# A change to a kernel

A Trainium2 kernel in raw Bass. Each change is traced through the code before it is run; then its result is given, and at the end why.

## The inputs

From the reference program:

~~~python
D_MODEL = 1024
BATCH = 1
SEQ = 512
DEPTH = 1
PLE_DIM = 256
MLA_HEADS = 4
QK_NOPE_DIM = 128
QK_ROPE_DIM = 64
QK_HEAD_DIM = QK_NOPE_DIM + QK_ROPE_DIM
V_HEAD_DIM = 128
Q_LORA_RANK = 256
KV_LORA_RANK = 128
ROPE_THETA = 10000.0
MLA_WIDTH = MLA_HEADS * V_HEAD_DIM
Q_BLOCK = 128
MLSTM_HEADS = 4
MLSTM_HEAD_DIM = 128
MLSTM_WIDTH = MLSTM_HEADS * MLSTM_HEAD_DIM
CONV_WIDTH = 4
CHUNK = 64
D_MIX = MLA_WIDTH + MLSTM_WIDTH
IN_SIZES = (Q_LORA_RANK, KV_LORA_RANK, QK_ROPE_DIM, MLSTM_WIDTH, MLSTM_WIDTH, MLSTM_WIDTH, MLSTM_WIDTH, MLSTM_HEADS, MLSTM_HEADS)
D_IN = sum(IN_SIZES)
D_FF = ((8 * D_MODEL + 3 * 256 - 1) // (3 * 256)) * 256
EPS = 1e-6
DIFF_HEADS = 4
DIFF_HEAD_DIM = 64
DIFF_WIDTH = DIFF_HEADS * 2 * DIFF_HEAD_DIM
FOX_HEADS = 8
FOX_HEAD_DIM = 64
FOX_WIDTH = FOX_HEADS * FOX_HEAD_DIM
MIX_WIDTH = DIFF_WIDTH + FOX_WIDTH
IN_COLS = 3 * DIFF_WIDTH + 3 * FOX_WIDTH + FOX_HEADS
D_FF_2 = 4 * D_MODEL
N_BUCKETS = 32
MAX_DISTANCE = 128
NEG = -1e30
def setup_inputs(seed=0):
    out = dict(first_inputs(seed))
    for name, value in second_inputs(seed + 1).items():
        if name != "x":
            out[name + "_2"] = value
    return out
def setup_inputs(seed=0):
    import zlib
    import numpy as np
    out = dict(_drawn_inputs(seed))
    spreads = {}
    factors = {'q_norm': 4.841,
     'kv_norm': 2.756,
     'conv_b': 14.835,
     'gate_bias_i': 200.0,
     'b_f_2': 48.032,
     'lam_q1_2': 200.0,
     'lam_k1_2': 4.229,
     'lam_q2_2': 120.336,
     'lam_k2_2': 21.592,
     'subln_g_2': 2.743,
     'mlstm_norm': 5.226}
    for name, (base, spread) in spreads.items():
        noise = np.random.default_rng([zlib.crc32(name.encode()), seed]).standard_normal(out[name].shape)
        drawn = base * np.exp(spread * noise) if base else spread * noise
        out[name] = __import__('jax').numpy.asarray(drawn.astype(out[name].dtype))
    for name, factor in factors.items():
        out[name] = (out[name] * factor).astype(out[name].dtype)
    return out
~~~

## The kernel

This version passes the check below. Parts that the changes do not touch are left out, as marked.

~~~python
import math
from contextlib import ExitStack
import numpy as np
import concourse.bass as bass
from concourse import mybir
F32 = mybir.dt.float32
F32R = mybir.dt.float32r
I32 = mybir.dt.int32
ALU = mybir.AluOpType
ACT = mybir.ActivationFunctionType
AXIS_X = mybir.AxisListType.X
P = 128
S = 512
ST = S // P
D = 1024
KD = D // P
# ... lines 17 to 19 left out
ML_H, ML_D, ML_W, TAPS = 4, 128, 512, 4
# ... lines 21 to 42 left out
SLAB = 8
PHASES = [("mv", 4), ("gates1", 1), ("mq", 4), ("mk", 4), ("mo0", 1), ("mo1", 1), ("mo2", 1), ("mo3", 1),
          ("cq0", 1), ("cq1", 1), ("ckv", 1), ("kpe", 1), ("uqpe", 1), ("ukv", 1),
          ("uq", 1), ("out1", KD), ("glu", 2 * KF1), ("down1", 3 * KD), ("proj", 2), ("ple", KD),
          ("dv", 4), ("dq0", 1), ("dk0", 1), ("dq1", 1), ("dk1", 1), ("dq2", 1), ("dk2", 1), ("dq3", 1), ("dk3", 1),
          ("fq0", 1), ("fk0", 1), ("fq1", 1), ("fk1", 1), ("gates2", 1), ("fv", 4),
          ("fq2", 1), ("fk2", 1), ("fq3", 1), ("fk3", 1), ("out2", KD),
          ("up_0", HALF2), ("down_0", 2 * KD), ("up_1", HALF2), ("down_1", 2 * KD)]
GROUP = 4
SLAB0, NSLABS = {}, 0
for _name, _n in PHASES:
    SLAB0[_name] = NSLABS
# ... lines 55 to 72 left out
    _add += _a
ADDS = {name: a for name, _, a in NORMS}
SPLITS = ([f"mv{t}" for t in range(ST)] + [f"mq{h}" for h in range(4)] + [f"mk{h}" for h in range(4)] + ["r"]
          + ["cq0", "cq1", "ckv", "kpe0", "kpe1", "qpe0", "qpe1"] + [f"v{t}" for t in range(ST)]
          + [f"kn{h}" for h in range(4)] + [f"qn{h}" for h in range(4)] + ["p0", "p1"]
          + [f"dv{t}" for t in range(ST)] + ["dq0", "dk0"] + [f"bias{h}" for h in range(4)]
          + ["dq1", "dk1", "dq2", "dk2", "dq3", "dk3", "fq0", "fk0", "fq1", "fk1"]
          + ["ncum"] + [f"fv{t}" for t in range(ST)] + ["fq2", "fk2", "fq3", "fk3"])
SPLIT_NO = {name: n for n, name in enumerate(SPLITS)}
ATTN = ["ml", "mla", "df", "fx"]
HEADS = {"ml": ML_H, "mla": MLA_H, "df": DF_H, "fx": FX_H}
PER_UNIT = {"ml": (2, 1), "mla": (1, 1), "df": (2, 2), "fx": (1, 1)}
# ... lines 85 to 91 stand in the diff
_s = _e = _u = _h = 0
for _name in ATTN:
    SCORE0[_name], EXP0[_name], UNIT0[_name], HEAD0[_name] = _s, _e, _u, _h
    _s += HEADS[_name] * ST * PER_UNIT[_name][0]
    _e += HEADS[_name] * ST * PER_UNIT[_name][1]
    _u += HEADS[_name] * ST
    _h += HEADS[_name]
NEXP = _e
LAG_EXP, LAG_NORM, LAG_T, LAG_LO, LAG_PV = 1, 2, 3, 4, 5
LAG_HEAD = LAG_PV + ST
LAG_TAIL = {"ml": LAG_PV + 1, "mla": LAG_PV + 1, "df": LAG_HEAD + 2, "fx": LAG_PV + 1}
PAIR_START, PAIR_COLS = (0, 3 * P), 11 * P
MIX_HI, MIX_LO, SET = 0, 8, 16
# ... lines 105 to 107 left out
PROB, MO, TMP, SSUM, SQ, RSTD, NTILES = 0, 4, 8, 10, 11, 13, 14
RANK_SQ = (PROB + 3, SQ + 1, MO + 2)
# ... lines 110 to 112 left out
SCORE_BANKS = {"ml": (0, 1, 2, 6), "mla": (0, 1, 2), "df": (0, 1, 2, 6), "fx": (0, 1, 2)}
CTX_BANKS = {"ml": (5,), "mla": (5, 6), "df": (5,), "fx": (5, 6)}
def at(n, it, per):
    return it * per + n
# ... lines 117 to 119 left out
def first_turn(it):
    return isinstance(it, int) and it == 0
def plan_psum(sem):
    uses, freed = {}, {}
    def use(key, bank, full, free, turns=1, step=0):
        uses[key] = (bank, freed.get(bank), full)
        freed[bank] = (free[0], free[1] + (turns - 1) * step)
    def slab(name, n=0):
        return (sem.slab_used, SLAB0[name] + n + 1)
    def split(name):
        return (sem.operand_lo, SPLIT_NO[name] + 1)
    def stat(name, used, value, bank_of=STAT_BANK):
        n = NORM_NO[name]
        use(("stat", name), bank_of, (sem.stat_ready, n + 1), (sem.root_done, n + 1))
        use(("spread", name), bank_of, (sem.spread_ready, n + 1), (used, value))
    def fill(key):
        if key[:2] == "qn":
            filled = slab("uq") if key == "qn3" else (sem.operand_filled, int(key[2]))
            use(key, STAT_BANK, filled, split(key))
        elif key[:2] == "mo":
            use(key, STAT_BANK, slab(key), (sem.gate_in, int(key[2]) + 1))
        else:
            use(key, STAT_BANK, slab(key), (sem.projected, PROJECTED.index(key) + 1))
    def attention(a, tail=None):
# ... lines 144 to 150 left out
        for u in range(HEADS[a] * ST):
            for j in range(per):
# ... lines 153 to 157 left out
                use(("score", a, u, j), SCORE_BANKS[a][(per * u + j) % len(SCORE_BANKS[a])], (sem.score_ready, n + 1), free)
            n = UNIT0[a] + u
            use(("pT", a, u), PT_BANKS[n % 2], (sem.pT_ready, n + 1), (sem.pT_lo, n + 1))
            if u % ST == ST - 1:
                n = HEAD0[a] + u // ST
                free = {"ml": (sem.sq_done, SQ0.get(f"ml{u // ST}", 0) + 1), "df": (sem.ctx_scaled, u // ST + 1)}
                use(("ctx", a, u // ST), CTX_BANKS[a][u // ST % len(CTX_BANKS[a])], (sem.ctx_ready, (UNIT0[a] + u + 1) // 2), free.get(a, (sem.mix_lo, n + 1)))
    use("lambda", 0, (sem.lambda_ready, 1), (sem.lambda_exp, 1))
    for t in range(ST):
        use(f"mv{t}", t, slab("mv", 3), split(f"mv{t}"))
    stat("attn_pre", sem.rstd_copied, 1)
    use("gates1", 4, slab("gates1"), (sem.gate_rows, 2))
    for n, name in enumerate([f"mq{h}" for h in range(4)] + [f"mk{h}" for h in range(4)]):
        use(name, (5, 6, 0, 1, 2, 3, 5, 6)[n], slab(name[:2], int(name[2])), (sem.conv_in, n + 1))
    for h in range(2):
        use(f"mo{h}", h, slab(f"mo{h}"), (sem.gate_in, h + 1))
    use("gate_cols", 4, (sem.gate_cols_ready, 1), (sem.gate_cols_done, 1))
    use("bias", STAT_BANK, (sem.bias_ready, 1), (sem.bias_row, 1))
    attention("ml", 1)
    for n, name in enumerate(("cq0", "cq1", "ckv")):
        use(name, n, slab(name), (sem.rank_copied, n + 1))
    use("kpe", 3, slab("kpe"), (sem.rope_read, 1))
# ... lines 180 to 182 left out
    for n in range(4):
        use(f"qpe{n}", (0, 1, 2, 6)[n], slab("uqpe"), (sem.rope_read, 2 + n // 2))
    for t in range(ST):
        use(f"v{t}", (4, 7, 0, 1)[t], (sem.values_ready, t + 1), split(f"v{t}"))
    for h in range(4):
        use(f"kn{h}", (2, 6, 4, 7)[h], slab("ukv") if h == 3 else (sem.keys_ready, h + 1), split(f"kn{h}"))
    use("qn0", 0, (sem.first_head, 1), split("qn0"))
    attention("mla")
    for i in range(2):
        use(("out1", i), i, (sem.slab_used, SLAB0["out1"] + i + 1), (sem.out_copied, i + 1), 4, 2)
    stat("attn_post", sem.y_scaled, KD)
    stat("ffn_pre", sem.rstd_copied, 2)
    def glu_free(i):
        return (sem.gate_scaled if i % 2 == 0 else sem.up_scaled, i // 2 + 1)
    for i in range(GROUP):
        use(("first", "glu", i), i, (sem.slab_used, SLAB0["glu"] + GROUP), glu_free(i))
    for i in range(4):
        use(("glu", i), (4, 5, 6, 0)[i], (sem.slab_used, SLAB0["glu"] + i + 1), glu_free(i), KF1 // 2, 2)
    for i in range(2):
        use(("down1", i), i, (sem.slab_used, SLAB0["down1"] + 3 * i + 3), (sem.out_copied, KD + i + 1), 4, 2)
    stat("ffn_post", sem.y_scaled, 2 * KD)
    for n in range(KD):
        use(f"proj{n}", (2, 3, 4, 5, 6, 0, 1, 2)[n], (sem.slab_used, SLAB0["proj"] + n // 4 + 1), (sem.proj_done, n + 1))
    for i in range(GROUP):
        use(("first", "ple", i), 3 + i, (sem.slab_used, SLAB0["ple"] + GROUP), (sem.ple_sigmoid, i + 1))
    for i in range(2):
        use(("ple", i), i, (sem.slab_used, SLAB0["ple"] + i + 1), (sem.ple_sigmoid, i + 1), 4, 2)
    for t in range(ST):
        use(f"dv{t}", t, slab("dv", 3), split(f"dv{t}"))
    stat("pre_2", sem.rstd_copied, 3)
    for n, name in enumerate(("dq0", "dk0", "dq1")):
        use(name, (5, 6, 4)[n], slab(name), (sem.projected, n + 1))
    attention("df", ML_H + 1)
    use("gates2", 0, slab("gates2"), (sem.forget_row, 1))
    for t in range(ST):
        use(f"fv{t}", t + 3, slab("fv", 3), split(f"fv{t}"))
    attention("fx")
    for i in range(2):
        use(("out2", i), i, (sem.slab_used, SLAB0["out2"] + i + 1), (sem.out_copied, 2 * KD + i + 1), 4, 2)
    stat("post_2", sem.y_scaled, 3 * KD)
    stat("mlp_pre_2", sem.rstd_copied, 4)
    for half in range(2):
        if half == 0:
            for i in range(GROUP):
                use(("first", "up", i), (0, 1, 4, 5)[i], (sem.slab_used, SLAB0["up_0"] + GROUP), (sem.relu_done, i + 1))
                if i < 2:
                    use(("second", "up", i), 2 + i, (sem.slab_used, SLAB0["up_0"] + GROUP + i + 1), (sem.relu_done, GROUP + i + 1))
        for i in range(2):
            use(("up", half, i), (6, 0)[i], (sem.slab_used, SLAB0[f"up_{half}"] + i + 1),
                (sem.relu_done, half * HALF2 + i + 1), HALF2 // 2, 2)
        for i in range(2):
            use(("down", half, i), 2 + i, (sem.slab_used, SLAB0[f"down_{half}"] + 2 * i + 2),
                (sem.half_copied if half == 0 else sem.half_added, i + 1), 4, 2)
    stat("mlp_post_2", sem.y_scaled, 4 * KD)
    return uses
class Semaphores:
    def __init__(self, new):
        self.slab_hi = new("slab_hi")
        self.slab_lo = new("slab_lo")
        self.slab_used = new("slab_used")
# ... lines 243 to 257 left out
        self.h_done = new("h_done")
# ... lines 259 to 303 left out
        self.proj_done = new("proj_done")
        self.ple_sigmoid = new("ple_sigmoid")
# ... lines 306 to 328 left out
def build(nc, xT, pT_in, pos_in, cols_in, square_in, onehot_in, relb_in, stream, out):
    scratch = nc.dram_tensor("bias_rows", [DF_H, S], F32, kind="Internal").ap()
    with ExitStack() as ctx:
        def sb(name, shape, dt):
            return ctx.enter_context(nc.sbuf_tensor(name, shape, dt))
# ... lines 334 to 353 left out
        bank = [ctx.enter_context(nc.psum_tensor(f"bank{n}", [P, S], F32)) for n in range(8)]
        ident = square[:, 0]
        ident_r, mask_r, flip_r = (square_r[:, n] for n in range(3))
        def t(n):
            return tiles[:, n]
# ... lines 359 to 362 left out
        sem = Semaphores(lambda name: ctx.enter_context(nc.semaphore(name)))
        uses = plan_psum(sem)
        slab_loaded = [ctx.enter_context(nc.semaphore(f"slab_loaded{n}")) for n in range(2)]
        x_loaded = [ctx.enter_context(nc.semaphore(f"x_loaded{k}")) for k in range(KD)]
        def full(eng, key, it=0, step=0):
            b, _, (filled, value) = uses[key]
            eng.wait_ge(filled, at(value, it, step))
            return bank[b]
# ... lines 371 to 405 left out
        def _(sp):
            def load(n, slot):
                sp.dma_start(raw[:, slot], stream[n]).then_inc(slab_loaded[slot], 16)
# ... lines 409 to 412 left out
            with sp.Fori(1, NSLABS // 2) as it:
                for n in range(2):
                    sp.wait_ge(sem.slab_lo, it * 2 + (n - 1))
                    load(it * 2 + n, n)
            for n in range(NSLABS // 2 * 2, NSLABS):
                sp.wait_ge(sem.slab_lo, n - 1)
                load(n, n % 2)
            for k in range(KD):
                sp.wait_ge(sem.h_done, 4 * KD + k + 1)
# ... lines 422 to 424 left out
        def _(pool):
# ... lines 426 to 443 left out
            for k in range(2):
                pool.dma_start(t(TMP + k), pT_in[k * P:(k + 1) * P, :]).then_inc(sem.p_loaded, 16)
# ... lines 446 to 452 left out
        def _(pe):
            def claim(key):
                b, before, _ = uses[key]
                if before:
                    pe.wait_ge(*before)
                return bank[b]
            def three(o, ws, xs, first, last):
                pe.matmul(o, ws[0], xs[0], start=first, stop=False)
                pe.matmul(o, ws[0], xs[1], start=False, stop=False)
                return pe.matmul(o, ws[1], xs[0], start=False, stop=last)
            def slab(n, slot, blk, width=P):
                return [w[:, slot, blk * P:blk * P + width] for w in (w_hi, w_lo)]
            def arrived(name, n=0, it=0, step=0):
                s = SLAB0[name] + n
                pe.wait_ge(sem.slab_lo, at(s + 1, it, step))
                return s % 2
            def u(k):
                return u_hi[:, k], u_lo[:, k]
# ... lines 471 to 474 left out
            def features(key, slot, blk, xs):
                o = claim(key)
                for k, x in enumerate(xs):
                    last = three(o[:, :], slab(0, slot, blk + k), x, k == 0, k == len(xs) - 1)
                return last
            def tokens(key, name, fresh=None, norm=None):
                for n in range(KD // 2):
                    slot = arrived(name, n)
                    for k in (2 * n, 2 * n + 1):
                        if fresh is not None:
                            u_ready(fresh, k)
                        for i in range(ST):
# ... lines 487 to 489 left out
                            last = three(o[:, :], x, w, k == 0, k == KD - 1)
                            if norm and k == KD - 1 and i == 0:
                                stat(norm)
                    last.then_inc(sem.slab_used, 1)
            def group(keys, name, r, norm=None):
                for n in range(KD // 2):
                    slot = arrived(name, n)
                    for k in (2 * n, 2 * n + 1):
                        u_ready(r, k)
                        for i, key in enumerate(keys):
                            o = claim(key) if k == 0 else bank[uses[key][0]]
                            last = three(o[:, :], slab(0, slot, (k % 2) * GROUP + i), u(k), k == 0, k == KD - 1)
                            if norm and k == KD - 1 and i == 0:
                                stat(norm)
                    last.then_inc(sem.slab_used, 1)
            def stat(name):
                o = claim(("stat", name))
                if name == "cq":
                    pe.wait_ge(sem.sq_done, SQ0[name] + 2)
                    for i in range(ST):
                        for k in range(2):
                            last = pe.matmul(o[:, i:i + 1], t(RANK_SQ[k])[:, i * P:(i + 1) * P], col("one"), start=k == 0, stop=k == 1)
                    last.then_inc(sem.stat_ready, 1)
# ... lines 513 to 518 left out
                for i in range(ST):
                    last = pe.matmul(o[:, i:i + 1], squares[:, i * P:(i + 1) * P], col("one"), start=True, stop=True)
                last.then_inc(sem.stat_ready, 1)
            def spread(name):
# ... lines 523 to 525 left out
                for i in range(ST):
                    last = pe.matmul(o[:, i * P:(i + 1) * P], rstds[:, n, i:i + 1].to_broadcast([P, P]), ident, start=True, stop=True)
                last.then_inc(sem.spread_ready, 1)
            def projection(key):
                features(key, arrived(key), 0, [u(k) for k in range(KD)]).then_inc(sem.slab_used, 1)
            def attention(a, score, values, tail, fill=projection):
                units = HEADS[a] * ST
                for step in range(units + LAG_TAIL[a]):
                    v = step - LAG_PV
                    if 0 <= v < units and v % 2:
# ... lines 536 to 558 left out
                        last = pe.matmul(both, first_w[1], first_x[0], start=False, stop=True)
                        last.then_inc(sem.ctx_ready, 1)
# ... lines 561 to 563 left out
                    if 0 <= v < units:
# ... lines 565 to 568 left out
                        for j in range(i + 1):
                            last = pe.transpose(o[:, j * P:(j + 1) * P], tiles[:, src, j * P:(j + 1) * P], ident)
                        last.then_inc(sem.pT_ready, 1)
# ... lines 572 to 583 left out
            features("gates1", arrived("gates1"), 0, [u(k) for k in range(KD)]).then_inc(sem.slab_used, 1)
            spread("attn_pre")
            for name in ("mq", "mk"):
                for h in range(ML_H):
                    features(f"{name}{h}", arrived(name, h), 0, [u(k) for k in range(KD)]).then_inc(sem.slab_used, 1)
            for h in range(2):
                features(f"mo{h}", arrived(f"mo{h}"), 0, [u(k) for k in range(KD)]).then_inc(sem.slab_used, 1)
            o = claim("gate_cols")
            pe.wait_ge(sem.gate_scanned, 1)
            for n in range(2):
                for i in range(ST):
                    c = (n * ST + i) * ML_H
                    last = pe.transpose(o[:, c:c + ML_H], tiles[0:ML_H, TMP + n, i * P:(i + 1) * P], square[0:ML_H, 0, 0:ML_H])
            last.then_inc(sem.gate_cols_ready, 1)
            pe.wait_ge(sem.onehot_loaded, 32)
            pe.matmul(claim("bias")[0:DF_H, :], rel_bias, onehot, start=True, stop=True).then_inc(sem.bias_ready, 1)
# ... lines 600 to 619 left out
            slot = arrived("uqpe")
            pe.wait_ge(sem.operand_lo, SPLIT_NO["cq1"] + 1)
            for n in range(4):
                last = features(f"qpe{n}", slot, 2 * n, [u(0), u(1)])
            last.then_inc(sem.slab_used, 1)
            slot = arrived("ukv")
            pe.wait_ge(sem.operand_lo, SPLIT_NO["ckv"] + 1)
            for i in range(ST):
                x = [part[:, 2, i * P:(i + 1) * P] for part in (u_hi, u_lo)]
                three(claim(f"v{i}")[:, :], x, slab(0, slot, 4, S), True, True).then_inc(sem.values_ready, 1)
            for h in range(MLA_H):
                features(f"kn{h}", slot, h, [u(2)]).then_inc(sem.slab_used if h == MLA_H - 1 else sem.keys_ready, 1)
            spread("ml3")
            uq = arrived("uq")
            features("qn0", uq, 0, [u(0), u(1)]).then_inc(sem.first_head, 1)
            def mla_fill(key):
                h = int(key[2])
                features(key, uq, 2 * h, [u(0), u(1)]).then_inc(sem.slab_used if h == MLA_H - 1 else sem.operand_filled, 1)
# ... lines 638 to 648 left out
            def output_projection(name, norm, heads):
                pe.wait_ge(sem.mix_lo, heads)
                def turn(it):
                    for i in range(2):
                        slot = arrived(name, i, it, 2)
                        key = (name, i)
                        o = claim(key) if first_turn(it) else bank[uses[key][0]]
                        if not first_turn(it):
                            pe.wait_ge(sem.out_copied, at((0 if name == "out1" else 2 * KD) + i + 1 - 2, it, 2))
                        for k in range(KD):
                            last = three(o[:, :], slab(0, slot, k), pair(MIX_HI + k, MIX_LO + k), k == 0, k == KD - 1)
                        last.then_inc(sem.slab_used, 1)
# ... lines 661 to 663 left out
                stat(norm)
                spread(norm)
            output_projection("out1", "attn_post", 8)
            group([("first", "glu", i) for i in range(GROUP)], "glu", 1, "ffn_pre")
            def glu(it):
                for i in range(4):
                    slot = arrived("glu", i, it, 4)
                    o = claim(("glu", i)) if isinstance(it, int) else bank[uses[("glu", i)][0]]
                    if not isinstance(it, int):
                        pe.wait_ge(sem.gate_scaled if i % 2 == 0 else sem.up_scaled, at(i // 2 + 1 - 2, it, 2))
                    for k in range(KD):
                        last = three(o[:, :], slab(0, slot, k), u(k), k == 0, k == KD - 1)
                        if isinstance(it, int) and i == 0 and k == 0:
                            spread("ffn_pre")
                    last.then_inc(sem.slab_used, 1)
# ... lines 679 to 681 left out
            def down1(it):
                for i in range(2):
                    o = None
                    for n in range(3):
                        slot = arrived("down1", 3 * i + n, it, 6)
                        if n == 0:
                            key = ("down1", i)
                            o = claim(key) if first_turn(it) else bank[uses[key][0]]
                            if not first_turn(it):
                                pe.wait_ge(sem.out_copied, at(KD + i + 1 - 2, it, 2))
                        for k in range(SLAB * n, min(SLAB * n + SLAB, KF1)):
                            if first_turn(it) and i == 0:
                                pe.wait_ge(sem.hidden_lo, k + 1)
                            last = three(o[:, :], slab(0, slot, k % SLAB), pair(k, KF1 + k), k == 0, k == KF1 - 1)
                        last.then_inc(sem.slab_used, 1)
            down1(0)
            with pe.Fori(1, KD // 2) as it:
                down1(it)
            stat("ffn_post")
            pe.wait_ge(sem.operand_lo, SPLIT_NO["p1"] + 1)
            for n in range(2):
                slot = arrived("proj", n)
                for m in range(4):
                    last = features(f"proj{4 * n + m}", slot, 2 * m, [u(6), u(7)])
                    if n == 0 and m == 1:
                        spread("ffn_post")
                last.then_inc(sem.slab_used, 1)
            group([("first", "ple", i) for i in range(GROUP)], "ple", 2)
            def ple(it):
                for i in range(2):
                    slot = arrived("ple", i, it, 2)
                    key = ("ple", i)
                    o = claim(key) if isinstance(it, int) else bank[uses[key][0]]
                    if not isinstance(it, int):
                        pe.wait_ge(sem.ple_sigmoid, at(i + 1 - 2, it, 2))
                    for k in range(KD):
                        last = three(o[:, :], slab(0, slot, k), u(k), k == 0, k == KD - 1)
                    last.then_inc(sem.slab_used, 1)
            for it in range(GROUP // 2, KD // 2):
                ple(it)
            tokens("dv", "dv", fresh=3, norm="pre_2")
            spread("pre_2")
            for key in ("dq0", "dk0", "dq1"):
                projection(key)
            def df_score(n, h, i):
                w = (i + 1) * P
                if n == 0:
                    pe.wait_ge(sem.operand_lo, SPLIT_NO["bias3"] + 1)
                if i == 0:
                    pe.wait_ge(sem.operand_lo, SPLIT_NO[f"dk{h}"] + 1)
                near = min(w, BIAS_W)
                for j in range(2):
                    rows = slice(j * DF_D, (j + 1) * DF_D)
                    o = claim(("score", "df", n, j))
                    three(o[:, 0:w], pair(QH + h, QL + h, rows, slice(i * P, w)), pair(KH + h, KL + h, rows, slice(0, w)), True, False)
# ... lines 737 to 742 left out
            features("gates2", arrived("gates2"), 0, [u(k) for k in range(KD)]).then_inc(sem.slab_used, 1)
            tokens("fv", "fv")
            def fx_score(n, h, i):
                w = (i + 1) * P
                o = claim(("score", "fx", n, 0))
# ... lines 748 to 752 left out
                three(o[:, 0:w], pair(QH + h // 2, QL + h // 2, rows, slice(i * P, w)),
# ... lines 754 to 758 left out
            attention("fx", fx_score, lambda h, j: pair(VH + j, VL + j, cols_=slice(h // 2 * P, (h // 2 + 1) * P)), False)
            output_projection("out2", "post_2", 20)
            group([("first", "up", i) for i in range(GROUP)], "up_0", 4, "mlp_pre_2")
            for half in range(2):
                first_loop = 0 if half else GROUP // 2
                def up(it, half=half, first_loop=first_loop):
                    for i in range(2):
                        slot = arrived(f"up_{half}", i, it, 2)
                        key = ("second", "up", i) if half == 0 and isinstance(it, int) and it == first_loop else ("up", half, i)
                        o = claim(key) if isinstance(it, int) else bank[uses[key][0]]
                        if not isinstance(it, int):
                            pe.wait_ge(sem.relu_done, at(half * HALF2 + i + 1 - 2, it, 2))
                        for k in range(KD):
                            last = three(o[:, :], slab(0, slot, k), u(k), k == 0, k == KD - 1)
                            if half == 0 and isinstance(it, int) and it == first_loop and i == 0 and k == 0:
                                spread("mlp_pre_2")
                        last.then_inc(sem.slab_used, 1)
# ... lines 776 to 780 left out
                def down(it, half=half):
                    for i in range(2):
                        o = None
                        for n in range(2):
                            slot = arrived(f"down_{half}", 2 * i + n, it, 4)
                            if n == 0:
                                key = ("down", half, i)
                                free = sem.half_copied if half == 0 else sem.half_added
                                o = claim(key) if first_turn(it) else bank[uses[key][0]]
                                if not first_turn(it):
                                    pe.wait_ge(free, at(i + 1 - 2, it, 2))
                            for k in range(SLAB * n, SLAB * n + SLAB):
                                if first_turn(it) and i == 0:
                                    pe.wait_ge(sem.hidden_lo, KF1 + half * HALF2 + k + 1)
                                last = three(o[:, :], slab(0, slot, k % SLAB), pair(k, HALF2 + k), k == 0, k == HALF2 - 1)
                            last.then_inc(sem.slab_used, 1)
# ... lines 797 to 802 left out
        def _(act):
            def slab_hi(s, it=0, step=0):
                s += 1
                if isinstance(it, int) and at(s, it, step) >= NSLABS:
                    return
                act.wait_ge(slab_loaded[s % 2], at((s // 2 + 1) * 16, it, step // 2 * 16))
                if s >= 2:
                    act.wait_ge(sem.slab_used, at(s - 1, it, step))
                nc.scalar.activation(w_hi[:, s % 2], raw[:, s % 2], ACT.Copy).then_inc(sem.slab_hi, 1)
            def operand_hi(name, dst, src, scale=1.0):
                nc.scalar.activation(dst, src, ACT.Copy, scale=scale).then_inc(sem.operand_hi, 1)
            def root(name, width, eps="eps"):
                n = NORM_NO[name]
                o = full(act, ("stat", name))
                nc.scalar.activation(roots[:, n], o[:, 0:ST], ACT.Sqrt, scale=1.0 / width, bias=col(eps)).then_inc(sem.root_done, 1)
            def square_into(name, k, src):
                n = NORM_NO[name]
                if k == 0:
                    if n:
                        act.wait_ge(sem.stat_ready, n)
                    dst = t(SSUM)
                else:
                    if k > 2:
                        act.wait_ge(sem.ssum_done, ADD0[name] + k - 2)
                    dst = t(SQ + k % 2)
# ... lines 828 to 834 stand in the diff
                    if norm:
                        square_into(norm, k, h_sb[:, k])
                    if k % 2:
                        slab_hi(s + k // 2)
                if norm:
                    root(norm, D)
            def rows_of_factors(name):
                nc.scalar.activation(t(RSTD), full(act, ("spread", name))[:, :], ACT.Copy).then_inc(sem.rstd_copied, 1)
            def tokens_hi(name, dst, norm=None):
                if norm:
                    act.wait_ge(sem.rstd_done, NORM_NO[norm] + 1)
                for i in range(ST):
                    operand_hi(None, ar(dst + i), full(act, f"{name}{i}")[:, :], rstds[:, NORM_NO[norm], i:i + 1] if norm else 1.0)
            def attention(a, softmax, head, filled=None):
# ... lines 849 to 851 left out
                for step in range(units + LAG_TAIL[a]):
# ... lines 853 to 859 left out
                    if 0 <= v < units:
                        n = UNIT0[a] + v
                        w = (v % ST + 1) * P
                        o = full(act, ("pT", a, v))
# ... lines 864 to 868 left out
                    if step in FILLS[a] and a != "mla":
                        slab_hi(SLAB0[FILLS[a][step]])
                    head(step)
            def softmax_exp(a):
                def run(n, h, i, j):
# ... lines 874 to 876 left out
                    o = bank[uses[("score", a, n, j)][0]]
# ... lines 878 to 881 left out
            slab_hi(-1)
            nc.scalar.activation(lam_exp[:, :], full(act, "lambda")[:, 0:2], ACT.Exp).then_inc(sem.lambda_exp, 1)
# ... lines 884 to 919 left out
            nc.scalar.activation(bias_rows, full(act, "bias")[0:DF_H, :], ACT.Copy).then_inc(sem.bias_row, 1)
            def ml_filled(key):
# ... lines 922 to 931 left out
                elif key == "mo3":
                    act.wait_ge(sem.bias_stored, 16)
                    for h in range(ML_H):
                        act.wait_ge(sem.gate_in, h + 1)
                        nc.scalar.activation(t(MO + h), t(MO + h), ACT.Sigmoid).then_inc(sem.out_gate, 1)
# ... lines 937 to 943 left out
            def normed_head(a, mix, ctx_first):
                def run(step):
# ... lines 946 to 952 left out
                    if h is not None:
                        act.wait_ge(sem.head_normed, (0 if a == "ml" else ML_H) + h + 1)
                        nc.scalar.activation(ar(MIX_HI + mix + h), t(TMP + 1), ACT.Copy).then_inc(sem.mix_hi, 1)
# ... lines 956 to 989 left out
            def plain_head(a, rows):
                def run(step):
                    if a == "mla" and step == 2:
                        act.wait_ge(sem.head_normed, ML_H)
                        nc.scalar.activation(ar(MIX_HI + 4 + ML_H - 1), t(TMP + 1), ACT.Copy).then_inc(sem.mix_hi, 1)
                    h = at_head(a, step, LAG_HEAD)
                    if h is not None:
                        r, tile = rows(h)
                        nc.scalar.activation(arena[r, MIX_HI + tile], full(act, ("ctx", a, h))[r, :], ACT.Copy).then_inc(sem.mix_hi, 1)
                return run
            attention("mla", softmax_exp("mla"), plain_head("mla", lambda h: (slice(0, P), h)), mla_filled)
            def copy_and_square(name, norm, slabs, it):
                for i in range(2):
                    for n in range(slabs):
                        slab_hi(SLAB0[name] + slabs * i + n, it, 2 * slabs)
                    o = full(act, (name, i), it, 2 * slabs)
                    m = at(i, it, 2)
                    if not first_turn(it):
                        act.wait_ge(sem.ssum_done, at(ADD0[norm] + i, it, 2))
# ... lines 1009 to 1015 left out
            pre_hi(1, lambda k: act.wait_ge(sem.h_done, k + 1), SLAB0["glu"], "ffn_pre", "ffn_pre_norm")
            def glu(it):
                for i in range(4):
                    if not isinstance(it, int) or 4 * it + i > GROUP + 2:
                        slab_hi(SLAB0["glu"] + i, it, 4)
                    m = i // 2
                    if i % 2 == 0:
                        act.wait_ge(sem.gate_scaled, at(m + 1, it, 2))
                        nc.scalar.activation(t(TMP + m), t(TMP + m), ACT.Silu).then_inc(sem.silu_done, 1)
                    else:
                        act.wait_ge(sem.hidden_scaled, at(m + 1, it, 2))
                        nc.scalar.activation(arena[:, at(m, it, 2)], t(SQ + m), ACT.Copy).then_inc(sem.hidden_hi, 1)
                        if first_turn(it):
                            slab_hi(SLAB0["glu"] + GROUP + 1 + m)
            rows_of_factors("ffn_pre")
            slab_hi(SLAB0["glu"] + GROUP)
# ... lines 1032 to 1034 left out
                glu(it)
            nc.scalar.activation(root_table[:, :], col("one"), ACT.Sqrt)
            copy_and_square("down1", "ffn_post", 3, 0)
            act.wait_ge(sem.p_loaded, 32)
            for k in range(2):
                operand_hi(f"p{k}", u_hi[:, 6 + k], t(TMP + k))
            with act.Fori(1, KD // 2) as it:
                copy_and_square("down1", "ffn_post", 3, it)
            root("ffn_post", D)
            for n in range(2):
                slab_hi(SLAB0["proj"] + n)
            def keep_projection(k):
                for n in range(k + 1 if k else 0, min(k + 2, KD)):
                    act.wait_ge(sem.y_scaled, KD + n + 1)
                    nc.scalar.activation(t(n), full(act, f"proj{n}")[:, :], ACT.Copy).then_inc(sem.proj_done, 1)
# ... lines 1050 to 1057 stand in the diff
                    nc.scalar.activation(t(TMP + i), o[:, :], ACT.Sigmoid).then_inc(sem.ple_sigmoid, 1)
            for it in range(KD // 2):
                ple(it)
            pre_hi(3, lambda k: act.wait_ge(sem.h_done, 2 * KD + k + 1), SLAB0["dv"], "pre_2", "ln_attn_pre_2")
            slab_hi(SLAB0["dq0"])
            tokens_hi("dv", VH, "pre_2")
            rows_of_factors("pre_2")
            def projected_hi(key):
                n, h = PROJECTED.index(key), int(key[2])
                scale = {"dq": DF_SCALE, "fq": FX_SCALE}.get(key[:2], 1.0)
                act.wait_ge(sem.projected, n + 1)
                operand_hi(key, ar((QH if key[1] == "q" else KH) + h), t(TMP), scale)
            projected_hi("dq0")
            slab_hi(SLAB0["dk0"])
            projected_hi("dk0")
            slab_hi(SLAB0["dq1"])
            act.wait_ge(sem.bias_loaded, 16)
            for b in range(DF_H):
                operand_hi(f"bias{b}", bias_tile(0, b), tiles[:, MO + b, 0:BIAS_W])
# ... lines 1077 to 1081 left out
            slab_hi(SLAB0["gates2"])
# ... lines 1083 to 1087 left out
            for n in range(2):
                slab_hi(SLAB0["fv"] + n)
            act.wait_ge(sem.forget_cum, 1)
            operand_hi("ncum", arena[0:FX_H, ROWS_HI], tiles[0:FX_H, PROB + 3])
            for n in range(2, 4):
                slab_hi(SLAB0["fv"] + n)
            tokens_hi("fv", VH, "pre_2")
            attention("fx", softmax_exp("fx"), plain_head("fx", fx_rows), projected_hi)
# ... lines 1096 to 1100 left out
            pre_hi(4, lambda k: act.wait_ge(sem.h_done, 3 * KD + k + 1), SLAB0["up_0"], "mlp_pre_2", "ln_mlp_pre_2")
            slab_hi(SLAB0["up_0"] + GROUP)
            rows_of_factors("mlp_pre_2")
            for half in range(2):
                first = KF1 + half * HALF2
                def up(it, half=half, first=first):
                    for i in range(2):
                        grouped = half == 0 and isinstance(it, int) and it < GROUP // 2
                        if not (half == 0 and isinstance(it, int) and 2 * it + i <= GROUP + 3):
                            slab_hi(SLAB0[f"up_{half}"] + i, it, 2)
                        act.wait_ge(sem.hidden_scaled, at(first + i + 1, it, 2))
                        nc.scalar.activation(arena[:, at(i, it, 2)], t(SQ + i), ACT.Copy).then_inc(sem.hidden_hi, 1)
# ... lines 1113 to 1119 left out
                def down(it, half=half):
                    for i in range(2):
# ... lines 1122 to 1127 left out
                        else:
                            act.wait_ge(sem.half_added, at(i + 1, it, 2))
                            if not first_turn(it):
                                act.wait_ge(sem.ssum_done, at(ADD0["mlp_post_2"] + i, it, 2))
# ... lines 1132 to 1139 left out
        def _(dve):
# ... lines 1141 to 1153 left out
            def slab_lo(s, it=0, step=0):
                s += 1
                if isinstance(it, int) and at(s, it, step) >= NSLABS:
                    return
                dve.wait_ge(sem.slab_hi, at(s + 1, it, step))
                low(w_lo[:, s % 2], raw[:, s % 2], w_hi[:, s % 2]).then_inc(sem.slab_lo, 1)
# ... lines 1160 to 1167 left out
            def add_square(name, k, it=0, step=0, before=0):
                dve.wait_ge(sem.sq_done, at(SQ0[name] + k + 1, it, step))
                if before or not isinstance(it, int):
                    dve.wait_ge(sem.ssum_done, at(ADD0[name] + before, it, step))
# ... lines 1172 to 1198 left out
            def post_norm(name, gain, then=None):
# ... lines 1200 to 1205 left out
                def scaled(k):
                    if k >= 2:
                        dve.wait_ge(sem.h_done, done + k - 1)
                    stt(t(TMP + k % 2), t(k), col(gain, k), factor[:, :], ALU.mult, ALU.mult).then_inc(sem.y_scaled, 1)
                def added(k):
                    dve.wait_ge(sem.y_scaled, p + k + 1)
                    tt(h_sb[:, k], h_sb[:, k], t(TMP + k % 2), ALU.add).then_inc(sem.h_done, 1)
# ... lines 1213 to 1328 left out
            def rank(key):
                n = ("cq0", "cq1", "ckv").index(key)
                tt(t(PROB + n), full(dve, key)[:, :], t(RSTD), ALU.mult).then_inc(sem.rank_copied, 1)
# ... lines 1332 to 1375 left out
            def ml_normed(h):
# ... lines 1377 to 1379 left out
                tt(t(TMP + 1), t(TMP), t(MO + h), ALU.mult).then_inc(sem.head_normed, 1)
# ... lines 1381 to 1426 left out
            tt(tiles[low_rows, TMP + 1], o[high_rows, :], tiles[high_rows, SIN], ALU.mult).then_inc(sem.rope_read, 1)
            dve.wait_ge(sem.rope_read, 1)
            link(tt(tiles[low_rows, TMP], tiles[low_rows, TMP], tiles[low_rows, TMP + 1], ALU.add))
            tt(tiles[low_rows, TMP], tiles[low_rows, TMP], tiles[low_rows, RSTD], ALU.mult).then_inc(sem.rope_added, 1)
# ... lines 1431 to 1434 left out
            for n in range(2):
# ... lines 1436 to 1438 left out
                tt(t(TMP + 1), swapped[:, :], t(SIN), ALU.mult).then_inc(sem.rope_read, 1)
                dve.wait_ge(sem.rope_read, 2 + n)
                tt(t(TMP), t(TMP), t(TMP + 1), ALU.add).then_inc(sem.rope_added, 1)
# ... lines 1442 to 1450 left out
            def plain_head(a, rows_of):
                def run(step):
# ... lines 1453 to 1457 left out
                    if h is not None:
                        r, tile = rows_of(h)
                        mix_low(a, h, r, tile, bank[uses[("ctx", a, h)][0]][r, :])
                return run
            attention("mla", softmax("mla", one_softmax("mla")), row_maxima("mla"), plain_head("mla", lambda h: (slice(0, P), h)), None, mla_split)
            def sum_squares(name, norm, slabs, it):
                for i in range(2):
                    for n in range(slabs):
                        slab_lo(SLAB0[name] + slabs * i + n, it, 2 * slabs)
                    add_square(norm, i, it, 2, before=1 + i)
# ... lines 1468 to 1473 left out
            def hidden(m, tile, lo, first, it):
                dve.wait_ge(sem.hidden_hi, at(first + tile + 1, it, 2))
                low(arena[:, at(lo + tile, it, 2)], t(SQ + m), arena[:, at(tile, it, 2)]).then_inc(sem.hidden_lo, 1)
            def glu(it):
                for i in range(4):
                    if not isinstance(it, int) or 4 * it + i > GROUP + 2:
                        slab_lo(SLAB0["glu"] + i, it, 4)
                    m = i // 2
                    o = full(dve, ("first", "glu", i) if first_turn(it) else ("glu", i), it, 4)
                    if i % 2 == 0:
                        if not first_turn(it):
                            dve.wait_ge(sem.hidden_lo, at(m - 1, it, 2))
                        tt(t(TMP + m), o[:, :], t(RSTD), ALU.mult).then_inc(sem.gate_scaled, 1)
                    else:
                        tt(t(SQ + m), o[:, :], t(RSTD), ALU.mult).then_inc(sem.up_scaled, 1)
                        dve.wait_ge(sem.up_scaled, at(m + 1, it, 2))
                        dve.wait_ge(sem.silu_done, at(m + 1, it, 2))
                        tt(t(SQ + m), t(SQ + m), t(TMP + m), ALU.mult).then_inc(sem.hidden_scaled, 1)
                        hidden(m, m, KF1, 0, it)
                        if first_turn(it):
                            slab_lo(SLAB0["glu"] + GROUP + 1 + m)
            slab_lo(SLAB0["glu"] + GROUP)
            have_factors(2)
            glu(0)
            glu(1)
            with dve.Fori(2, KF1 // 2) as it:
                glu(it)
            clear_sum("ffn_post")
            sum_squares("down1", "ffn_post", 3, 0)
            for k in range(2):
                operand_lo(f"p{k}", u_lo[:, 6 + k], t(TMP + k), u_hi[:, 6 + k])
            with dve.Fori(1, KD // 2) as it:
                sum_squares("down1", "ffn_post", 3, it)
            inverse_root("ffn_post")
            for n in range(2):
# ... lines 1509 to 1516 stand in the diff
                dve.wait_ge(sem.ple_scaled, m + 1)
                tt(h_sb[:, m], h_sb[:, m], gate, ALU.add).then_inc(sem.h_done, 1)
            for m in range(KD):
                ple(m)
            for k in range(KD):
                pre_lo(k, 3, SLAB0["dv"], "pre_2", "ln_attn_pre_2")
            slab_lo(SLAB0["dq0"])
            tokens_lo("dv", VH, VL, "pre_2")
            have_factors(3)
            def projected(key):
                n = PROJECTED.index(key)
                o = full(dve, key)
                if n:
                    dve.wait_ge(sem.operand_lo, SPLIT_NO[PROJECTED[n - 1]] + 1)
                tt(t(TMP), o[:, :], t(RSTD), ALU.mult).then_inc(sem.projected, 1)
            def projected_lo(key):
# ... lines 1533 to 1535 left out
                operand_lo(key, ar(lo + h), t(TMP), ar(hi + h), scale)
            projected("dq0")
            projected_lo("dq0")
            slab_lo(SLAB0["dk0"])
            projected("dk0")
            projected_lo("dk0")
            slab_lo(SLAB0["dq1"])
# ... lines 1543 to 1551 left out
            def df_head(step):
                h = at_head("df", step, LAG_HEAD)
                if h is not None:
                    o = full(dve, ("ctx", "df", h))
# ... lines 1556 to 1561 left out
                if h is not None:
                    factor = rstd(f"df{h}")
                    stt(t(TMP + 1), t(SQ + h % 2), sub_gain[:, 0:1], factor[:, :], ALU.mult, ALU.mult).then_inc(sem.head_normed, 1)
# ... lines 1565 to 1569 left out
            dve.wait_ge(sem.ctx_ready, UNIT0["fx"] // 2)
# ... lines 1571 to 1599 left out
            for half in range(2):
                first = KF1 + half * HALF2
                def up(it, half=half, first=first):
                    for i in range(2):
# ... lines 1604 to 1613 left out
                        stt(t(TMP + i), o[:, :], 0.0, t(RSTD), ALU.max, ALU.mult).then_inc(sem.relu_done, 1)
                        if not (first_turn(it) and i == 0):
                            hidden(1 - i, i - 1, HALF2, first, it)
                        dve.wait_ge(sem.relu_done, at(n, it, 2))
                        tt(t(SQ + i), t(TMP + i), t(TMP + i), ALU.mult).then_inc(sem.hidden_scaled, 1)
# ... lines 1619 to 1652 left out
def pack(i):
# ... lines 1654 to 1691 left out
    for half in range(2):
        first = half * FF2 // 2
        if half == 0:
            slabs += by_group(i["w_up_2"])
            first = GROUP * P
# ... lines 1697 to 1754 left out
~~~

## The check

Each version is built for the chip and then run in the instruction-level simulator with its race detector on. The run must end, and the outputs must be finite and agree with the reference within bounds. A version can fail by a data race, a semaphore race, a deadlock, NaN or inf, wrong values, a read of memory that it has not written, or a refusal by the build. The simulator fills memory that was never written with NaN and refuses most reads of bytes that still belong to an earlier tile.

## Change 1, to the kernel above

~~~diff
--- before.py
+++ after.py
@@ -85,7 +85,7 @@
 FILLS = {"ml": {0: "mo2", 1: "mo3", 17: "cq0", 18: "cq1", 19: "ckv", 20: "kpe"},
          "mla": {0: "qn1", 2: "qn2", 4: "qn3"},
          "df": {0: "dk1", 1: "dq2", 3: "dk2", 5: "dq3", 7: "dk3", 9: "fq0", 13: "fk0", 17: "fq1", 21: "fk1"},
-         "fx": {0: "fq2", 1: "fk2", 2: "fq3", 3: "fk3"}}
+         "fx": {0: "fq2", 5: "fk2", 10: "fq3", 15: "fk3"}}
 DRAIN = [("ml", step) for step in FILLS["ml"] if step >= HEADS["ml"] * ST]
 PROJECTED = ["dq0", "dk0", "dq1", "dk1", "dq2", "dk2", "dq3", "dk3", "fq0", "fk0", "fq1", "fk1", "fq2", "fk2", "fq3", "fk3"]
 SCORE0, EXP0, UNIT0, HEAD0 = {}, {}, {}, {}
@@ -828,7 +828,7 @@
                 nc.scalar.activation(dst, src, ACT.Square).then_inc(sem.sq_done, 1)
             def pre_hi(r, ready, s, norm=None, gain=None, also=None):
                 for k in range(KD):
-                    if also:
+                    if also and not norm:
                         also(k)
                     ready(k)
                     nc.scalar.activation(u_hi[:, k], h_sb[:, k], ACT.Copy, scale=col(gain, k) if gain else 1.0).then_inc(sem.u_hi, 1)
@@ -1050,8 +1050,9 @@
             pre_hi(2, lambda k: act.wait_ge(sem.h_done, KD + k + 1), SLAB0["ple"], also=keep_projection)
             def ple(it):
                 for i in range(2):
-                    if it >= GROUP // 2:
-                        slab_hi(SLAB0["ple"] + 2 * it + i)
+                    m = 2 * it + i
+                    if m == 2 or GROUP <= m < KD - 1:
+                        slab_hi(SLAB0["ple"] + max(m + 1, GROUP))
                     o = full(act, ("first", "ple", 2 * it + i) if it < GROUP // 2 else ("ple", i), it, 0 if it < GROUP // 2 else 2)
                     if it:
                         act.wait_ge(sem.h_done, 2 * KD + 2 * it + i - 1)
@@ -1509,8 +1510,8 @@
                 slab_lo(SLAB0["proj"] + n)
             post_norm("ffn_post", "ffn_post_norm", lambda k: pre_lo(k, 2, SLAB0["ple"]))
             def ple(m):
-                if m >= GROUP:
-                    slab_lo(SLAB0["ple"] + m)
+                if m == 2 or GROUP <= m < KD - 1:
+                    slab_lo(SLAB0["ple"] + max(m + 1, GROUP))
                 gate = t(TMP + m % 2)
                 dve.wait_ge(sem.ple_sigmoid, m + 1)
                 tt(gate, gate, t(m), ALU.mult).then_inc(sem.ple_scaled, 1)
~~~

### Trace

1. The hunks in order.
 - `FILLS["fx"]`: steps 0,1,2,3 become 0,5,10,15. Touches slabs fq2, fk2, fq3, fk3 and out2's first, STAT_BANK uses, `slab_hi`, `slab_lo`, `slab_used`, `projected`, `operand_lo`.
 - `pre_hi`: `if also:` becomes `if also and not norm:`. Touches the moment of `also(k)`.
 - ACT `ple`: conversions into `w_hi` slots move to m=2,4,5,6, with a new slab argument.
 - DVE `ple`: the same move for `w_lo`.

2. FILLS, slabs. Does every slab still arrive in order? `slab_hi(s)` converts slab s+1 and waits `slab_used` >= s, counted in the old s. The fv loop with n=3 converts fq2. Step 0 converts fk2, step 5 converts fq3 after fq2 is used, step 10 converts fk3 after fk2 is used, and step 15 converts the first out2 slab after fq3 is used. PE fills fq2 at 0, fk2 at 5, fq3 at 10, fk3 at 15, so the conversions at steps 5, 10 and 15 each wait on an earlier fill, and step 0's waits on fv's last slab, used before them. The step count is 8*4 + 6 = 38, so all four steps are reached. No cycle appears.

3. FILLS, operands. Is a projection late for its head? `fx_score` reads `QH + h // 2`. Heads 4 and 5 start at unit 16 and need fq2 and fk2, filled at 0 and 5. Heads 6 and 7 start at unit 24 and need fq3 and fk3, filled at 10 and 15. The order of SPLITS and PROJECTED is kept. The body of the waits in lines 748 to 752 is left out, but the spacing leaves at least 9 steps. The df table already fills at steps up to 21 through the same `fill` route. The t(TMP) reuse is ordered by `dve.wait_ge(sem.operand_lo, SPLIT_NO[PROJECTED[n - 1]] + 1)`. No fault is found in the printed lines.

4. `pre_hi`. The printed call with `also` is `pre_hi(2, ..., SLAB0["ple"], also=keep_projection)`, with norm None. The condition gives the same result, so `keep_projection` still runs. The other printed calls pass no `also`. Nothing changes there; a call in an omitted line cannot be judged.

5. `ple`, which slabs. `pre_hi(2)` calls `slab_hi(s + k // 2)` for k=1,3,5,7, which converts ple1 to ple4. Before the change, m=4,5,6,7 call `slab_hi` with ple+4..ple+7 and convert ple5, ple6, ple7 and ple8, which is dv0. After it:
 - m=2: max(3,4)=4, converts ple5.
 - m=4: 5, converts ple6.
 - m=5: 6, converts ple7.
 - m=6: 7, converts dv0.
 - m=7: none.
 The set and order are the same, and DVE's list matches. No slab is skipped or doubled, and `slab_hi` and `slab_lo` counts stay right.

6. Deadlock in `ple`? At m=2 ACT waits `slab_used` >= ple+4 (all four group slabs used), which `full` of ("first","ple",0) already required. At m=4 it waits ple+5, meaning ple4 used; ple4 was converted in `pre_hi` and PE's claim of bank 0 waits only for proj5's copy, `proj_done` >= 6. At m=5 it waits ple+6; ple5 came at m=2. At m=6 it waits ple+7; ple6 came at m=4. DVE makes the matching lo half before its wait on `ple_sigmoid` m+1, and for m=4 that needs only ACT's conversion. No cycle.

7. PSUM banks 0 and 1. The PE loop is `for it in range(GROUP // 2, KD // 2): ple(it)`, so it = 2, 3 as plain ints. Then `o = claim(key) if isinstance(it, int)`, and the guard `if not isinstance(it, int): pe.wait_ge(sem.ple_sigmoid, ...)` is never emitted. m=4 and m=6 both write bank 0, and m=5 and m=7 both write bank 1. `claim(("ple", 0))` waits in both trips on the same `before`: the previous user of bank 0, proj5, `proj_done` >= 6. It says nothing about the sigmoid of m=4. What then orders PE's m=6 write after ACT's m=4 read of bank 0?

8. Before the change. PE's m=6 starts with `arrived("ple", 0, 3, 2)`, `slab_lo` >= ple+7, so slab ple6 must be converted. ACT converted ple6 in its m=5 trip, behind m=4's Sigmoid on its queue; the Trainium skill's TensorE page describes ACT as strict FIFO. DVE's `slab_lo` for ple6 also stood at m=5, after `dve.wait_ge(sem.ple_sigmoid, 5)` of m=4, which is the completion of that Sigmoid. PE therefore had a semaphore path: Sigmoid m=4, `ple_sigmoid` 5, DVE, `slab_lo` ple+7, PE. For m=7, slab ple7 at m=6 followed `ple_sigmoid` 6. The slab order carried the bank order.

9. After the change. ACT in trip m=4 issues: wait `slab_used` >= ple+5, convert ple6, inc `slab_hi`; then `full` of ("ple",0); then wait `h_done` >= 2*KD+3; then the Sigmoid reading bank 0. DVE in trip m=4 issues: `slab_lo` for ple6, inc to ple+7; only then `wait_ge(sem.ple_sigmoid, 5)`. The last sigmoid count DVE has seen is 4, from m=3. PE finishes m=5 from slab ple5, sees `slab_lo` >= ple+7 and issues `pe.matmul(... start=True)` into bank 0. No wait on PE has the m=4 Sigmoid behind it.

10. Could another wait close it? `u(k)` has no wait in this loop: the group already waited for it with `u_ready`. `slab_used` is PE's own. SP's load of later slabs follows `slab_lo` and adds nothing about bank 0. `proj_done` is older. Timing favours the Sigmoid, since m=5 takes 24 matmuls, but duration is not an ordering. The same gap holds for bank 1: ple7 is now converted at m=5 before the Sigmoid of m=5, and DVE's lo half stands after `ple_sigmoid` 5 only, while m=7 writes bank 1.

11. The early ple5 at m=2. PE's m=5 is the first ple use of bank 1, covered by `proj_done` >= 7 for proj6. Slot ple5%2 was last read by ple3, covered by `slab_used`. This one is safe; only ple6 and ple7 broke the path.

12. Later users of banks 0 and 1: `dv0` and `dv1` claim with `ple_sigmoid` 7 and 8 through `uses`, at(i+1) plus 3*2. These are still guarded, so the damage is limited to m=6 and m=7.

13. Weighing. The FILLS and `pre_hi` hunks close, and slab counts and progress hold. The moved conversions remove the only order between ACT's Sigmoid read of bank 0 (m=4) and PE's overwrite (m=6), and likewise bank 1 (m=5, m=7). The missing order exists on every schedule, even where values come out right, and a race detector should report the PSUM write against the unordered read. The forecast is a data race.

Verdict before the run: it fails with a data race (chance of passing: 5 in 100).

### Result

The version failed with a data race.

~~~text
PsumBankConflict: PSUM bank conflict (core 0): PE WRITE(bank0) and the earlier Activation READ(bank0) both use PSUM bank 0, partitions 0-31, and nothing orders them: the earlier instruction is Activation instruction #397 and engine PE is only synchronized with Activation instructions through #396.
Prior Instruction I-6198 : ACT Activation wait:S[h_done]>=19 out=[dt.float32@tiles_set+4096:[[7168, 128], [1, 512]]] in=[dt.float32@bank0_set:[[512, 128], [1, 512]], 0, 1, 0] func=ActivationFunctionType.Sigmoid  update:S[ple_sigmoid]++1
Current Instruction I-2578 :  PE Matmult wait:S[proj_done]>=6 out=[dt.float32@bank0_set:[[512, 128], [1, 512]]] in=[dt.float32r@u_hi_set:[[4096, 128], [1, 512]], dt.float32r@w_hi_set:[[2048, 128], [1, 128]]] start_tensor_calc=True stop_tensor_calc=False tile_size=(128, 128) tile_position=(0, 0) 
~~~

## Trying a fix

Steps 7 to 9 found this fault: PE I-2578, waiting only `proj_done` >= 6, is the m=6 write of bank0, and Activation #397, waiting `h_done` >= 19, is the m=4 Sigmoid. PE itself must wait for that Sigmoid, and likewise for m=5 before m=7.

~~~diff
--- before.py
+++ after.py
@@ -713,5 +713,5 @@
                     key = ("ple", i)
                     o = claim(key) if isinstance(it, int) else bank[uses[key][0]]
-                    if not isinstance(it, int):
+                    if it > GROUP // 2:
                         pe.wait_ge(sem.ple_sigmoid, at(i + 1 - 2, it, 2))
                     for k in range(KD):
~~~

At it = 3 the wait comes to `ple_sigmoid` >= 5 for bank 0 and >= 6 for bank 1, the Sigmoids of m=4 and m=5. Neither needs PE's m=6 or m=7, so no cycle appears, and at it = 2 `claim` suffices. The moved conversions stay. The remaining risk is a second fault in the respaced `FILLS["fx"]`, whose plan and waits are partly left out. Chance of passing: 82 in 100.

The patched version passed the check.

The pass confirms that waits of `ple_sigmoid` >= 5 and >= 6 close both bank reuses without a deadlock; the patched version was not run on a chip. It cures the fault: each wait counts exactly the last reader of its bank, and no more order is added. A wait on PE itself was not the only cure, as the try says: a semaphore chain from the Sigmoid to PE, such as the one before change 1, would also order the accesses. All of change 1 stays, and only the overlap of PE's m=6 and m=7 writes with those reads, which was never legal, is given up. The `FILLS["fx"]` and `pre_hi` hunks passed with the rest, but no run tested either alone.

## Why change 1 failed

The Trainium skill's PSUM page gives the rule: two engines on the same bank and quadrant need an order between them, because the hardware does not arbitrate.

Before change 1, DVE's lo conversion of the next slab stood behind its wait on the earlier Sigmoid, so PE's `slab_lo` wait carried the bank order. Change 1 put the conversions of ple6 and ple7 ahead of the waits that mattered.

By the same page an overlap raises `PSUM_COLLISION` with wrong reads. A chip is therefore exposed; whether its timing reaches the overlap was not tested.

The trace in hindsight. The forecast was right. Steps 7 to 9 decided it and hold. Recounted: conversions of ple5, ple6, ple7 and dv0 at m=2, 4, 5, 6; `dv0` and `dv1` behind `ple_sigmoid` 7 and 8; 38 steps in "fx".

The bank 1 gap between m=5 and m=7, in step 10, follows from the same code but is not in the message; the patch closes it with the same line. Step 3 rested partly on the left-out lines of `fx_score`, and step 4 on the printed calls. The patched version leaves the `FILLS` and `pre_hi` edits as they were, which supports both closings in the simulator.

To carry over. When a change moves an instruction that signals a semaphore to an earlier place, such as a weight-slab conversion, check that each PSUM bank reuse still has the last reader ordered before it, by a direct wait or through a chain of other engines. A guard such as `if not isinstance(it, int)` emits no wait in an unrolled Python loop, so there the order must come from elsewhere.
